# A change to a kernel

A Trainium2 kernel in Tile. Each change is traced through the code before it is run; then its result is given, and at the end why.

## The inputs

From the reference program:

~~~python
D_MODEL = 1024
BATCH = 1
SEQ = 512
DEPTH = 2
N_A_LAYERS = DEPTH // 2
N_B_LAYERS = DEPTH - N_A_LAYERS
EPS = 1e-6
GDN_HEADS = 6
GDN_DK = 128
GDN_DV = 128
GDN_QK_W = GDN_HEADS * GDN_DK
GDN_V_W = GDN_HEADS * GDN_DV
CONV_K = 4
CHUNK = 64
SWA_HEADS = 12
SWA_KV_HEADS = 2
SWA_DH = 64
SWA_GROUP = SWA_HEADS // SWA_KV_HEADS
SWA_Q_W = SWA_HEADS * SWA_DH
KV_W = SWA_KV_HEADS * SWA_DH
WINDOW = 128
SWA_BLOCK = 128
ROPE_THETA = 500000.0
ROT_DIM = SWA_DH // 4
MEM_LEN = 256
MEM_HEADS = 4
MEM_DH = 64
MEM_W = MEM_HEADS * MEM_DH
D_MIX = GDN_V_W + MEM_W
GDN_IN = 2 * GDN_QK_W + 2 * GDN_V_W + 2 * GDN_HEADS + MEM_W
SWA_IN = SWA_Q_W + MEM_W
D_FF = -(-8 * D_MODEL // (3 * 256)) * 256
kernel_name = "yoco_gdn_swa_sink_memory_trunk"
_drawn_inputs = setup_inputs
def setup_inputs(seed: int = 0) -> dict:
    key = jax.random.key(seed)
    ks = jax.random.split(key, 24)
    f32 = jnp.float32
    def dense(k, shape, fan_in):
        return jax.random.normal(k, shape, f32) * (fan_in ** -0.5)
    def gain(k, shape):
        return 1.0 + 0.02 * jax.random.normal(k, shape, f32)
    x = jax.random.normal(ks[0], (BATCH, SEQ, D_MODEL), f32)
    mem = jax.random.normal(ks[1], (BATCH, MEM_LEN, D_MODEL), f32)
    positions = (jnp.arange(SEQ, dtype=jnp.int32)[None, :]
                 + jax.random.randint(ks[2], (BATCH, 1), 0, 4096, dtype=jnp.int32))
    dt0 = jnp.exp(jax.random.uniform(ks[15], (N_A_LAYERS, GDN_HEADS), f32,
                                     math.log(1e-3), math.log(1e-1)))
    return {
        "x": x,
        "mem": mem,
        "positions": positions,
        "ln_mix": gain(ks[3], (DEPTH, D_MODEL)),
        "ln_ffn": gain(ks[4], (DEPTH, D_MODEL)),
        "ln_mem": gain(ks[5], (D_MODEL,)),
        "w_mem_kv": dense(ks[6], (DEPTH, D_MODEL, 2 * MEM_W), D_MODEL),
        "w_out": dense(ks[7], (DEPTH, D_MIX, D_MODEL), D_MIX),
        "w_gate_up": dense(ks[8], (DEPTH, D_MODEL, 2 * D_FF), D_MODEL),
        "w_down": dense(ks[9], (DEPTH, D_FF, D_MODEL), D_FF),
        "gdn_w_in": dense(ks[10], (N_A_LAYERS, D_MODEL, GDN_IN), D_MODEL),
        "gdn_conv": dense(ks[11], (N_A_LAYERS, CONV_K, 2 * GDN_QK_W + GDN_V_W), CONV_K),
        "gdn_A_log": jnp.log(jax.random.uniform(ks[12], (N_A_LAYERS, GDN_HEADS), f32, 1.0, 16.0)),
        "gdn_dt_bias": dt0 + jnp.log(-jnp.expm1(-dt0)),
        "gdn_norm": gain(ks[13], (N_A_LAYERS, GDN_DV)),
        "swa_w_q": dense(ks[14], (N_B_LAYERS, D_MODEL, SWA_IN), D_MODEL),
        "swa_sinks": 0.5 * jax.random.normal(ks[16], (N_B_LAYERS, SWA_HEADS), f32),
        "ln_kv": gain(ks[17], (D_MODEL,)),
        "w_kv": dense(ks[18], (D_MODEL, 2 * KV_W), D_MODEL),
        "ln_final": gain(ks[19], (D_MODEL,)),
    }
def setup_inputs(seed=0):
    import zlib
    import numpy as np
    out = dict(_drawn_inputs(seed))
    spreads = {}
    factors = {'ln_mix': 3.149,
     'ln_ffn': 2.978,
     'ln_mem': 8.0,
     'gdn_norm': 4.822,
     'swa_sinks': 47.444,
     'ln_kv': 8.0,
     'ln_final': 7.98}
    for name, (base, spread) in spreads.items():
        noise = np.random.default_rng([zlib.crc32(name.encode()), seed]).standard_normal(out[name].shape)
        drawn = base * np.exp(spread * noise) if base else spread * noise
        out[name] = jnp.asarray(drawn.astype(out[name].dtype))
    for name, factor in factors.items():
        out[name] = (out[name] * factor).astype(out[name].dtype)
    return out
~~~

## The kernel

This version passes the check below. Parts that the changes do not touch are left out, as marked.

~~~python
import math
from contextlib import ExitStack, contextmanager
import numpy as np
import concourse.bass as bass
import concourse.tile as tile
from concourse import mybir
F32 = mybir.dt.float32
F32R = mybir.dt.float32r
I32 = mybir.dt.int32
AF = mybir.ActivationFunctionType
ALU = mybir.AluOpType
AX = mybir.AxisListType
PSUM = bass.MemoryType.PSUM
DRAM = bass.MemoryType.DRAM
P = 128
T = 512
D = 1024
KD = D // P
H = 6
NC = 4
NH = H * NC
ML = 256
DFF = 2816
FT = DFF // P
EPS = 1e-6
NEG = -1e30
BASE = 32
NB = P // BASE
LN_EXP = "natural_log_exp_and_others"
SILU_SIN = "silu_and_others"
G_MIX, G_FFN, G_MEM, G_KV, G_FIN = (0, 8), (16, 24), 32, 40, 48
G_CONV = 56
G_GDN = G_CONV + 18 * 4
G_N = G_GDN + 1
C_ID, C_U, C_ONE, C_CAUS, C_BAND = 0, 128, 256, 384, 512
C_SEL, C_INV, C_SIGN = 768, 780, 781
C_N = 782
INV_FREQ = [float.fromhex(s) for s in (
    "0x1.0000000000000p+0", "0x1.8d275e0000000p-3", "0x1.3411900000000p-5", "0x1.ddee9c0000000p-8",
    "0x1.72ba440000000p-10", "0x1.1f91f00000000p-12", "0x1.be21880000000p-15", "0x1.5a0f4e0000000p-17")]
SHUFFLE = list(range(8, 16)) + list(range(8)) + list(range(16, 32))
def _pieces(value, bits, n):
    out = []
    for _ in range(n - 1):
        q = 2.0 ** (math.floor(math.log2(abs(value))) - bits + 1)
        p = math.floor(value / q) * q
        out.append(p)
        value -= p
    out.append(float(np.float32(value)))
    return out
def constants():
# ... lines 52 to 62 left out
    for p in range(P):
        if p % 64 < 16:
            c[p, C_INV] = INV_FREQ[p % 8]
            c[p, C_SIGN] = -1.0 if p % 64 < 8 else 1.0
    return c
class Builder:
    def __init__(self, tc, a):
        self.tc, self.nc, self.a = tc, tc.nc, a
        self.n = 0
        self.table, self.table_ins, self.table_users = None, None, []
    def t(self, pool, shape, dtype=F32, tag=None, bufs=None, name=None):
        self.n += 1
        nm = f"{name or tag}_{self.n}"
        kw = {}
        if tag is not None:
            kw["tag"] = tag
        if bufs is not None:
            kw["bufs"] = bufs
        return pool.tile(shape, dtype, name=nm, **kw)
    @contextmanager
    def banks(self, **bufs):
        with self.tc.tile_pool(name="ps", bufs=1, space=PSUM, reuse_waits="tile") as pool:
            self.pp, self.pbufs = pool, bufs
            yield
    def bank(self, tag, shape=(P, T)):
        return self.t(self.pp, list(shape), F32, tag, self.pbufs[tag])
    def nosync(self, ins, after):
        self.tc.add_manual_dep(
            ins, after.name,
            mybir.DependencyInfo(mybir.DependencyClass.NoSync, mybir.DependencyReason.DATA),
            reason="order of activations")
    def use(self, table):
        if self.table == table:
            return
        pre = self.nc.scalar.preload_act_table_set(table).ins
        if self.table_ins is not None:
            self.nosync(pre, self.table_ins)
        for u in self.table_users:
            self.nosync(pre, u)
        self.table, self.table_ins, self.table_users = table, pre, []
    def fn(self, out, in_, func, **kw):
        ins = self.nc.scalar.activation(out, in_, func, **kw).ins
        self.nosync(ins, self.table_ins)
        self.table_users.append(ins)
        return ins
    def copy(self, out, in_, **kw):
        self.copied = self.nc.scalar.activation(out, in_, AF.Copy, **kw).ins
    def square(self, out, in_):
        return self.nc.scalar.activation(out, in_, AF.Square).ins
    def mm(self, out, lhsT, rhs, start=True, stop=True):
        self.nc.tensor.matmul(out, lhsT, rhs, start=start, stop=stop)
    def tr(self, out, in_):
        k = in_.shape[0]
        self.nc.tensor.transpose(out, in_, self.ident[:k, :k])
    def tt(self, eng, out, a, b, op):
        return eng.tensor_tensor(out=out, in0=a, in1=b, op=op).ins
    def stt(self, out, in0, scalar, in1, op0, op1):
        self.nc.vector.scalar_tensor_tensor(out=out, in0=in0, scalar=scalar, in1=in1, op0=op0, op1=op1)
    def ts(self, out, in0, s1, op0, s2=None, op1=None):
        kw = {} if op1 is None else {"op1": op1}
        self.nc.vector.tensor_scalar(out=out, in0=in0, scalar1=s1, scalar2=s2, op0=op0, **kw)
    def pair(self, pool, tag=None, bufs=None):
        if tag is None:
            tag, bufs = "", KD
        return tuple(self.t(pool, [P, T], F32R, tag + p, bufs) for p in "hl")
    def split(self, src, hi, lo, eng=None):
        self.copy(hi, src)
        self.tt(eng or self.nc.vector, lo, src, hi.bitcast(F32), ALU.subtract)
    def split_gain(self, src, gain, hi, lo):
        self.copy(hi, src, scale=gain)
        self.stt(lo, src, gain, hi.bitcast(F32), ALU.mult, ALU.subtract)
    def load(self, src, pool=None, bufs=2):
        raw = self.t(pool or self.wpool, [P, D], F32, "wraw", bufs)[:, :src.shape[1]]
        self.nc.sync.dma_start(raw, src)
        return raw
    def weight(self, src, eng=None, raw=None, parts=1):
        raw = self.load(src) if raw is None else raw
        n = raw.shape[1]
        hi = self.t(self.wpool, [P, D], F32R, "whi", 3)[:, :n]
        lo = self.t(self.wpool, [P, D], F32R, "wlo", 3)[:, :n]
        for i in range(parts):
            s = slice(i * n // parts, (i + 1) * n // parts)
            self.split(raw[:, s], hi[:, s], lo[:, s], eng or self.weng)
        return hi, lo
    def mm3(self, ps, w, k, act, start, stop):
        (wh, wl), (ah, al) = w, act
        s = slice(k * P, (k + 1) * P)
        self.mm(ps, wh[:, s], ah, start, False)
        self.mm(ps, wh[:, s], al, False, False)
        self.mm(ps, wl[:, s], ah, False, stop)
    def project(self, src, acts, tag="pj", order=range(KD)):
        w = self.weight(src)
        ps = self.bank(tag)
        for n, k in enumerate(order):
            self.mm3(ps, w, k, acts[k], n == 0, n == KD - 1)
        return ps
    def rsqrt(self, out, in_, mean, eps=None):
        self.fn(out, in_, AF.Ln, scale=1.0 / mean, bias=self.eps if eps is None else eps)
        self.fn(out, out, AF.Exp, scale=-0.5)
    def rstd_of(self, tiles, pool, out, eng=None, after=None):
        acc = None
        for x in tiles:
            sq = self.t(pool, [P, x.shape[1]], F32, "sq", 4)
            ins = self.square(sq, x)
            if after is not None:
                self.nosync(ins, after)
            if acc is None:
                acc = sq
            else:
                nxt = self.t(pool, [P, x.shape[1]], F32, "sqa", 2)
                self.tt(eng or self.nc.vector, nxt, acc, sq, ALU.add)
                acc = nxt
        ps = self.bank("g")[:, :x.shape[1]]
        self.mm(ps, self.ones, acc)
        self.rsqrt(out, ps, D)
        return acc
    def build(self):
        tc, nc, a = self.tc, self.nc, self.a
        with ExitStack() as st:
            opened = lambda name, **kw: tc.tile_pool(name=name, bufs=1, reuse_waits="tile", **kw)
            pool = lambda name, **kw: st.enter_context(opened(name, **kw))
            cp = pool("const")
            self.wpool, self.apool = pool("w"), pool("acta")
            self.dpool = pool("scratch", space=DRAM)
            self.load_constants(cp)
            self.weng = nc.gpsimd
            with opened("layer0", side="right") as self.mpool:
                with self.banks(pj=3, g=2, sc=3):
                    with opened("early", side="right") as ep:
                        self.mem_and_norm(ep)
                        self.gates(ep)
                    with opened("gdn", side="right") as gp:
                        mix = self.gdn(gp)
                    self.bpool, xp = pool("actb"), pool("x")
                    self.x = [self.t(xp, [P, T], F32, f"x{k}") for k in range(KD)]
                    for k in range(KD):
                        nc.sync.dma_start(self.x[k], a["xT"][:, k, :])
                    self.rstd, self.cosT, self.sinT = (self.t(xp, [P, T], F32, n) for n in ("rstd", "cosT", "sinT"))
                    h = self.output(xp, 0, mix, self.bpool)
                with opened("ffn0", side="right") as fp, self.banks(pj=4, g=4):
                    self.ffn(fp, xp, 0, h, self.apool, rope=True)
            with self.banks(pj=2, g=2, pt=2, sc=2):
                with opened("swa", side="right") as sp:
                    mix = self.swa(sp)
                h = self.output(xp, 1, mix, self.apool)
            with opened("ffn1", side="right") as fp, self.banks(pj=4, g=4):
                self.ffn(fp, xp, 1, h, self.bpool)
                self.final(fp)
    def load_constants(self, cp):
        nc, a = self.nc, self.a
        c = self.t(cp, [P, C_N], F32, "consts")
        g = self.t(cp, [P, G_N], F32, "gains")
        s = self.t(cp, [P, 24], F32, "small")
        nc.sync.dma_start(g, a["gains"])
        self.consts, self.gains, self.small = c, g, s
        self.ident = c[:, C_ID:C_ID + P]
        self.U = c[:, C_U:C_U + P]
        self.ones = c[:, C_ONE:C_ONE + P]
        self.caus = c[:, C_CAUS:C_CAUS + P]
        self.band = c[:, C_BAND:C_BAND + 2 * P]
        self.one = c[:, C_ONE:C_ONE + 1]
        v = self.t(cp, [P, 2], F32, "eps")
        nc.vector.memset(v[:, 0:1], EPS)
        nc.vector.memset(v[:, 1:2], EPS * EPS * P)
        self.eps, self.epsq = v[:, 0:1], v[:, 1:2]
    def fetch_constants(self):
        self.nc.sync.dma_start(self.consts, self.a["consts"])
        self.nc.sync.dma_start(self.small, self.a["small"].partition_broadcast(P))
    def gain(self, base, k):
        return self.gains[:, base + k:base + k + 1]
    def mem_and_norm(self, ep):
        nc, a = self.nc, self.a
        mem = self.t(ep, [P, KD, ML], F32, "mem")
        x = self.t(ep, [P, KD, T], F32, "x")
        mh = self.t(ep, [P, KD, ML], F32R, "mh")
        ml = self.t(ep, [P, KD, ML], F32R, "ml")
        self.use(LN_EXP)
        early = lambda src: self.load(src, ep, 6)
        raw = [self.t(ep, [P, D], F32, "wraw", 6)]
        for k in range(0, KD, 2):
            nc.sync.dma_start(mem[:, k:k + 2, :], a["memT"][:, k:k + 2, :])
            if k < 4:
                s = slice(k // 2 * T, (k // 2 + 1) * T)
                nc.sync.dma_start(raw[0][:, s], a["wmk"][0, 0][:, s])
        raw += [early(s) for s in (a["wmk"][0, 1], a["wmv"][0, 0], a["wmv"][0, 1])]
        self.fetch_constants()
        for k in range(KD):
            self.split_gain(mem[:, k, :], self.gain(G_MEM, k), mh[:, k, :], ml[:, k, :])
        raw += [early(s) for s in (a["wmk"][1, 0], a["wmk"][1, 1])]
        nc.sync.dma_start(x[:, 0:2, :], a["xT"][:, 0:2, :])
        raw += [early(s) for s in (a["wmv"][1, 0], a["wmv"][1, 1])]
        for k in range(2, KD, 2):
            nc.sync.dma_start(x[:, k:k + 2, :], a["xT"][:, k:k + 2, :])
        self.kept = {}
        mr = self.t(ep, [P, ML], F32, "mr")
        mc = self.t(ep, [P, 2], F32, "mc")
        xr = self.xr = self.t(self.mpool, [P, T], F32, "xr")
        mem_stats = lambda after: self.memory_stats(ep, mem, mr, mc, after)
        def keys(layer):
            ps, ks = [], []
            for m in range(2):
                w = self.weight(None, nc.gpsimd if layer else nc.vector, raw[4 * layer + m], 1 if m + layer else 2)
                ps.append(self.bank("pj")[:, :ML])
                for k in range(KD):
                    self.mm3(ps[m], w, k, (mh[:, k, :], ml[:, k, :]), k == 0, k == KD - 1)
            if layer == 0:
                mem_stats(self.copied)
            for m in range(2):
                kt = self.t(ep, [P, ML], F32, "kt", 2)
                self.tt(nc.vector, kt, ps[m], mr, ALU.mult)
                hl = self.keep(kt, layer, "mk", m, ep)
                if layer == 0:
                    ks.append(self.stack_keys(self.mpool, *hl, f"ms{m}"))
            return ks
        def values(layer):
            vs = []
            w = [self.weight(None, (nc.vector, nc.gpsimd)[j], raw[4 * layer + 2 + j]) for j in range(2)]
            for j in range(2):
                ps = self.bank("pj")[:, :ML]
                s = slice(j * P, (j + 1) * P)
                for k in range(KD):
                    wh, wl = w[k // 4]
                    c = slice((k % 4) * ML, (k % 4 + 1) * ML)
                    self.mm(ps, mh[:, k, s], wh[:, c], k == 0, False)
                    self.mm(ps, ml[:, k, s], wh[:, c], False, False)
                    self.mm(ps, mh[:, k, s], wl[:, c], False, k == KD - 1)
                vt = self.t(ep, [P, ML], F32, "kt", 2)
                self.copy(vt, ps, scale=mc[:, j:j + 1])
                vs.append(self.keep(vt, layer, "mv", j, self.mpool))
            return vs
        def norm():
            self.h = []
            for k in range(KD):
                self.h.append(self.pair(self.apool))
                self.split_gain(x[:, k, :], self.gain(G_MIX[0], k), *self.h[k])
        self.memK = keys(0)
        self.memV = values(0)
        wab = self.t(ep, [P, KD, 12], F32, "wab")
        nc.sync.dma_start(wab, a["wab"])
        w = self.wab = self.t(ep, [P, KD, 64], F32R, "wabs")
        nc.gpsimd.memset(w.bitcast(F32), 0.0)
        self.copy(w[:, :, 0:12], wab)
        self.tt(nc.vector, w[:, :, 32:44], wab, w[:, :, 0:12].bitcast(F32), ALU.subtract)
        keys(1)
# ... lines 307 to 309 left out
    def memory_stats(self, ep, mem, mr, mc, after):
        acc = self.rstd_of([mem[:, k, :] for k in range(KD)], ep, mr, after=after)
        pc = self.bank("g")
        for j in range(2):
            self.mm(pc[:, j:j + 1], acc[:, j * P:(j + 1) * P], self.one)
        self.rsqrt(mc, pc[:, 0:2], D)
    def keep(self, src, layer, name, m, pool):
        if layer == 0:
            hl = [self.t(pool, [P, ML], F32R, f"{name}{m}{p}") for p in "hl"]
            self.split(src, *hl)
            return hl
        if m == 0:
            self.kept[name] = self.t(self.dpool, [P, 2, ML], F32, name)
        self.nc.sync.dma_start(self.kept[name][:, m, :], src)
    def fetch(self, sp, name, tag):
        src = self.t(sp, [P, 2 * ML], F32, tag, 2)
        self.nc.sync.dma_start(src, self.kept[name].rearrange("p m i -> p (m i)"))
        hl = [self.t(sp, [P, 2 * ML], F32R, name + p) for p in "hl"]
        self.split(src, *hl)
        return hl
    def gates(self, ep):
        nc, a = self.nc, self.a
        w = self.wab
        ps = self.bank("pj")[:64, :]
        for k in range(KD):
            hi, lo = self.h[k]
            self.mm(ps, w[:, k, :], hi, k == 0, False)
            self.mm(ps, w[:, k, :], lo, False, k == KD - 1)
        ab = self.t(ep, [64, T], F32, "ab")
        self.tt(nc.vector, ab, ps, self.xr[:64], ALU.mult)
        pt = self.bank("g")
        sel = self.consts[:64, C_SEL:C_SEL + 12]
        for c in range(NC):
            self.mm(pt[:, c * 12:(c + 1) * 12], ab[:, c * P:(c + 1) * P], sel)
        pv = pt[:, 0:48].rearrange("p (c e) -> p e c", e=12)
        z = self.t(ep, [P, 12, NC], F32, "z")
        self.copy(z[:, 0:H, :], pv[:, 0:H, :])
        self.tt(nc.vector, z[:, H:, :], pv[:, H:, :],
                self.small[:, 6:12].unsqueeze(2).to_broadcast([P, H, NC]), ALU.add)
        l = self.t(ep, [P, 12, NC], F32, "l")
        self.stt(l, z, -1.0, z, ALU.mult, ALU.max)
        self.fn(l, l, AF.Exp, scale=-1.0)
        self.fn(l, l, AF.Ln, bias=self.one)
        self.lnb = self.t(self.mpool, [P, H, NC], F32, "lnb")
        self.stt(self.lnb, z[:, 0:H, :], 0.0, l[:, 0:H, :], ALU.min, ALU.subtract)
        ea = self.t(ep, [P, H], F32, "ea")
        self.fn(ea, self.small[:, 0:6], AF.Exp)
        g = self.t(ep, [P, H, NC], F32, "gate")
        self.stt(g, z[:, H:, :], 0.0, l[:, H:, :], ALU.max, ALU.add)
        self.stt(g, g, -1.0, ea.unsqueeze(2).to_broadcast([P, H, NC]), ALU.mult, ALU.mult)
        g2 = g.rearrange("p h c -> p (h c)")
        pg = self.bank("g")
        self.mm(pg[:NH, 64:64 + P], g2, self.U)
        self.mm(pg[:, 0:NH], self.U, g2)
        self.mm(pg[:, NH:2 * NH], self.ones, g2)
        row = self.t(ep, [NH, P], F32, "row")
        self.copy(row, pg[:NH, 64:64 + P])
        dr = self.t(self.dpool, [1, NH * P], F32, "dr")
        nc.sync.dma_start(dr.rearrange("o (n i) -> (o n) i", i=P), row)
        self.dr = dr
        self.ngc = self.t(self.mpool, [P, NH], F32, "ngc")
# ... lines 371 to 376 left out
        self.glc = self.t(self.mpool, [P, NH], F32, "glc")
        self.tt(nc.vector, self.glc, pg[:, NH:2 * NH], self.ngc, ALU.add)
    def normed(self, m):
        ps = self.project(self.a["win"][m], self.h)
        self.tt(self.nc.vector, ps, ps, self.xr, ALU.mult)
        return ps
    def conv_tile(self, m, out):
        ps = self.normed(m)
        tap = lambda j: self.gains[:, G_CONV + 4 * m + j:G_CONV + 4 * m + j + 1]
        self.copy(out, ps, scale=tap(3))
        for j in (2, 1, 0):
            s = 3 - j
            self.stt(out[:, s:], ps[:, :T - s], tap(j), out[:, s:], ALU.mult, ALU.add)
        return out
    def gdn(self, gp):
# ... lines 392 to 399 left out
        DT = [self.t(gp, [P, NC, P], F32, f"DT{h}") for h in range(H)]
# ... lines 401 to 405 left out
        N = [every[:, h * NC:(h + 1) * NC, :] for h in range(H)]
# ... lines 407 to 477 left out
        AT = DT
# ... lines 479 to 490 left out
        S = [None] * H
# ... lines 492 to 522 left out
    def base_inverse(self, gp, base_in):
# ... lines 524 to 528 left out
        L = big(0)
        nc.sync.dma_start(L.rearrange("p a b -> p (a b)"), base_in.rearrange("n b e -> (n b) e"))
        X = big(1)
# ... lines 532 to 543 left out
        for nm, src in (("basex", X), ("basext", Xt)):
# ... lines 545 to 559 left out
    def solve(self, gp, h, N, X64, Tt):
        X = X64[:, h * NC:(h + 1) * NC, :]
        B = BASE
        part = lambda ps, a, w: ps[:, a * w * NC:(a + 1) * w * NC].rearrange("p (c m) -> p c m", c=NC)
        ps = self.bank("sc")
# ... lines 565 to 578 left out
        ps = self.bank("sc")
        B = 2 * BASE
# ... lines 581 to 589 left out
    def scan_step(self, gp, h, c, S, kn, Tt, kg, vt, qg, AT, br):
        nc = self.nc
        i = h * NC + c
        s = slice(c * P, (c + 1) * P)
        ps = self.bank("sc", [P, 4, P])
        if S is None:
            R = vt[:, c, :]
        else:
            self.mm(ps[:, 0, :], kn[:, s], S)
            R = self.t(gp, [P, P], F32, "R", 3)
            self.stt(R, ps[:, 0, :], self.negc[:, i:i + 1], vt[:, c, :], ALU.mult, ALU.add)
        self.mm(ps[:, 1, :], Tt[:, c, :], R)
        v = self.t(gp, [P, P], F32, "vn", 3)
        self.copy(v, ps[:, 1, :], scale=br[:, c:c + 1])
        new = None
        if c < NC - 1:
            self.mm(ps[:, 3, :], kg[:, c, :], v)
            new = self.t(gp, [P, P], F32, "S", 6)
            if S is None:
                self.nc.vector.tensor_copy(new, ps[:, 3, :])
            else:
                self.stt(new, S, self.egl[:, i:i + 1], ps[:, 3, :], ALU.mult, ALU.add)
        if S is not None:
            self.mm(ps[:, 2, :], S, qg[:, c, :], True, False)
        self.mm(ps[:, 2, :], v, AT[:, c, :], S is None, True)
        self.copy(qg[:, c, :], ps[:, 2, :])
        return new
    def stack_queries(self, pool, hi, lo, tags=("qs0", "qs1")):
        out = [self.t(pool, [P, T], F32R, t, 3) for t in tags]
        for b in range(2):
            r = slice(64 * b, 64 * b + 64)
            o = slice(64 - 64 * b, 128 - 64 * b)
            self.nc.sync.dma_start(out[b][r].bitcast(F32), hi[r].bitcast(F32))
            self.nc.sync.dma_start(out[b][o].bitcast(F32), lo[r].bitcast(F32))
        return out
    def stack_keys(self, pool, hi, lo, name):
        out = []
        for b in range(2):
            r = slice(64 * b, 64 * b + 64)
            two = []
            for p, src in enumerate((hi, lo)):
                n = src.shape[1]
                d = self.t(pool, [P, n], F32R, f"{name}{b}{p}")
                for o in (slice(0, 64), slice(64, 128)):
                    self.nc.sync.dma_start(d[o].bitcast(F32), src[r].bitcast(F32))
                two.append(d)
            out.append(two)
        return out
    def attention(self, pool, q, kk, vv, m, out, sinks=None):
        nc = self.nc
        win = sinks is not None
        bufs = 2 if "pt" in self.pbufs else 1
        sm = [self.t(pool, [P, 2, 2, 2 * P], F32, "sm", 2 * bufs) for _ in range(2)]
        sm = [t[:, n] for t in sm for n in range(2)]
# ... lines 644 to 646 left out
        for n0 in range(0, NC, 2):
            for b in range(2):
                ps = self.bank("g", [P, 2, 2 * P])
                for n in (n0, n0 + 1):
                    ks = slice((n - 1) * P if n else 0, (n + 1) * P) if win else slice(0, ML)
                    c0 = P if win and n == 0 else 0
                    qs = slice(n * P, (n + 1) * P)
                    o = ps[:, n - n0, c0:]
                    self.mm(o, q[b][:, qs], kk[b][0][:, ks], True, False)
                    self.mm(o, q[b][:, qs], kk[b][1][:, ks], False, True)
                i = b * NC + n0
                if win:
                    for n in (n0, n0 + 1):
                        c0 = 0 if n else P
                        nc.vector.tensor_tensor_reduce(
                            out=sm[n][:, b, c0:], in0=ps[:, n - n0, c0:], in1=self.band[:, c0:], scale=1.0,
                            scalar=NEG, op0=ALU.add, op1=ALU.max, accum_out=mx[:, b * NC + n:b * NC + n + 1])
                else:
                    nc.vector.tensor_reduce(out=mx[:, i:i + 2], in_=ps, op=ALU.max, axis=AX.X)
                    self.ts(nm[:, i:i + 2], mx[:, i:i + 2], -0.125, ALU.mult)
                    for n in (n0, n0 + 1):
                        i = b * NC + n
                        self.fn(sm[n][:, b, :], ps[:, n - n0, :], AF.Exp, scale=0.125, bias=nm[:, i:i + 1],
                                accum_out=den[:, i:i + 1])
        if win:
            sk = sinks.unsqueeze(2).to_broadcast([P, 2, NC])
            v4 = lambda ap: ap.rearrange("p (b n) -> p b n", b=2)
            self.stt(v4(mx), v4(mx), 0.125, sk, ALU.mult, ALU.max)
            self.ts(nm, mx, -1.0, ALU.mult)
            es = self.t(pool, [P, 2 * NC], F32, "es", 2)
            self.tt(nc.vector, v4(es), v4(nm), sk, ALU.add)
            self.fn(es, es, AF.Exp)
            for n in range(NC):
                c0 = 0 if n else P
                for b in range(2):
                    i = b * NC + n
                    self.fn(sm[n][:, b, c0:], sm[n][:, b, c0:], AF.Exp, scale=0.125, bias=nm[:, i:i + 1],
                            accum_out=den[:, i:i + 1])
            self.tt(nc.vector, den, den, es, ALU.add)
        nc.vector.reciprocal(den, den)
        po = []
        for n in range(NC):
            if n % 2 == 0:
                po.append(self.bank("sc"))
            c0 = P if win and n == 0 else 0
            w = 2 * P - c0
            p = sm[n][:, :, c0:]
            dn = den.rearrange("p (b n) -> p n b", b=2)[:, n, :]
            if n % 2:
                for b in range(2):
                    self.copy(p[:, b], p[:, b], scale=dn[:, b:b + 1])
            else:
                self.tt(nc.gpsimd, p, p, dn.unsqueeze(2).to_broadcast([P, 2, w]), ALU.mult)
            pt = self.bank("pt" if "pt" in self.pbufs else "g", [P, 2, 2, P])
            k0 = c0 // P
            for j in range(k0, 2):
                for b in range(2):
                    self.tr(pt[:, j, b, :], sm[n][:, b, j * P:(j + 1) * P])
            th = self.t(pool, [P, 2, 2, P], F32R, "pth", bufs)
            tl = self.t(pool, [P, 2, 2, P], F32R, "ptl", bufs)
            self.copy(th[:, k0:], pt[:, k0:])
            self.tt(nc.vector, tl[:, k0:], pt[:, k0:], th[:, k0:].bitcast(F32), ALU.subtract)
            o = po[n // 2][:, (n % 2) * 2 * P:(n % 2 + 1) * 2 * P]
            for j in range(k0, 2):
                if win:
                    vh, vl = (x[:, n - 1 + j, :] for x in vv)
                else:
                    vh, vl = (x[:, m * P:(m + 1) * P] for x in vv[j])
                fh = th[:, j].rearrange("p b q -> p (b q)")
                fl = tl[:, j].rearrange("p b q -> p (b q)")
                self.mm(o, vh, fh, j == k0, False)
                self.mm(o, vh, fl, False, False)
                self.mm(o, vl, fh, False, j == 1)
        oh, ol = out
        for half in range(2):
            for b in range(2):
                r = slice(64 * b, 64 * b + 64)
                src = po[half][r].rearrange("p (n b q) -> p n b q", n=2, b=2)[:, :, b, :]
                c = slice(half * 2 * P, (half + 1) * 2 * P)
                hi = oh[r, c].rearrange("p (n q) -> p n q", n=2)
                self.copy(hi, src)
                self.tt(nc.vector, ol[r, c].rearrange("p (n q) -> p n q", n=2), src, hi.bitcast(F32), ALU.subtract)
    def output(self, xp, layer, mix, hpool):
        nc, a = self.nc, self.a
        self.weng = nc.vector
        h = []
        self.acc = None
        for m in range(KD):
            ps = self.project(a["wout"][layer, m], mix, ("pj", "pj", "g", "g")[m % 4],
                              (6, 7, 0, 1, 2, 3, 4, 5))
            self.tt(nc.vector, self.x[m], ps, self.x[m], ALU.add)
            hl = self.pair(hpool)
            self.split_gain(self.x[m], self.gain(G_FFN[layer], m), *hl)
            h.append(hl)
            self.acc = self.accumulate(xp, self.acc, self.x[m], m)
        return h
    def ffn(self, fp, xp, layer, h, apool, rope=False):
        nc, a = self.nc, self.a
        acc = self.acc
        half = FT // 2
        for f0 in (0, half):
            acts = []
            for f in range(f0, f0 + half):
                pg = self.project(a["wgu"][layer, 2 * f], h, "pj")
                pu = self.project(a["wgu"][layer, 2 * f + 1], h, "g")
                if f == 0:
                    self.rstd_from(acc)
                    self.use(SILU_SIN)
                g = self.t(fp, [P, T], F32, "fg", 2)
                self.tt(nc.vector, g, pg, self.rstd, ALU.mult)
                self.fn(g, g, AF.Silu)
                self.tt(nc.gpsimd, g, g, self.rstd, ALU.mult)
                u = self.t(fp, [P, T], F32, "fu", 2)
                self.tt(nc.vector, u, pu, g, ALU.mult)
                hl = self.pair(apool) if f - f0 < KD else self.pair(fp, f"ac{f - f0}")
                self.split(u, *hl)
                acts.append(hl)
                if rope and f == 4:
                    self.rope_tables(fp)
            self.acc = None
            for m in range(KD):
                ps = self.bank("pj")
                for j, n in ((0, 6), (6, 5)):
                    c = (f0 + j) * P
                    w = self.weight(a["wdn"][layer, m][:, c:c + n * P])
                    for k in range(n):
                        self.mm3(ps, w, k, acts[j + k], j + k == 0, j + k == half - 1)
                self.tt(nc.vector, self.x[m], ps, self.x[m], ALU.add)
                if f0:
                    self.acc = self.accumulate(xp, self.acc, self.x[m], m)
    def rstd_from(self, acc):
        self.use(LN_EXP)
        ps = self.bank("g")
        self.mm(ps, self.ones, acc)
        self.rsqrt(self.rstd, ps, D)
    def accumulate(self, pool, acc, x, m):
        sq = self.t(pool, [P, T], F32, "sq", 2)
        self.square(sq, x)
        if acc is None:
            return sq
        nxt = self.t(pool, [P, T], F32, "sqa", 2)
        self.tt(self.nc.vector if m > 4 else self.nc.gpsimd, nxt, acc, sq, ALU.add)
        return nxt
    def rope_tables(self, pool):
        nc, a = self.nc, self.a
        pi = self.t(pool, [P, T], I32, "rpi")
        nc.sync.dma_start(pi, a["positions"].partition_broadcast(P))
        r = self.t(pool, [P, T], F32, "rr")
        n = self.t(pool, [P, T], F32, "rn")
        nc.vector.tensor_copy(r, pi)
        self.ts(r, r, self.consts[:, C_INV:C_INV + 1], ALU.mult)
        magic = 1.5 * 2.0 ** 23
        for turn in (2 * math.pi * 4096, 2 * math.pi):
            self.ts(n, r, float(np.float32(1.0 / turn)), ALU.mult, magic, ALU.add)
            self.ts(n, n, -magic, ALU.add)
            for part in _pieces(turn, 7, 5):
                self.stt(r, n, -part, r, ALU.mult, ALU.add)
        self.ts(r, r, math.pi * (1 - 1e-7), ALU.min, -math.pi * (1 - 1e-7), ALU.max)
        sn = self.t(pool, [P, T], F32, "rsn")
        self.fn(sn, r, AF.Sin)
        self.ts(self.sinT, sn, self.consts[:, C_SIGN:C_SIGN + 1], ALU.mult)
        self.ts(r, r, math.pi / 2, ALU.add)
        self.ts(n, r, math.pi, ALU.is_gt, -2 * math.pi, ALU.mult)
        self.tt(nc.vector, r, r, n, ALU.add)
        self.ts(r, r, math.pi * (1 - 1e-7), ALU.min, -math.pi * (1 - 1e-7), ALU.max)
        self.fn(self.cosT, r, AF.Sin)
    def rope(self, pool, ps, hi, lo):
        nc = self.nc
        q = self.t(pool, [P, T], F32, "rq", 2)
        s = self.t(pool, [P, T], F32, "rs", 2)
        nc.vector.stream_shuffle(s, ps, SHUFFLE)
        self.tt(nc.vector, q, ps, self.cosT, ALU.mult)
        self.tt(nc.vector, s, s, self.sinT, ALU.mult)
        self.tt(nc.vector, q, q, s, ALU.add)
        self.split(q, hi, lo)
    def swa(self, sp):
        nc, a = self.nc, self.a
        self.weng = nc.gpsimd
        part = lambda t, m: t[:, m * ML:(m + 1) * ML]
        memK = self.stack_keys(sp, *self.fetch(sp, "mk", "rq"), "ms")
        memK = [[[part(t, m) for t in two] for two in memK] for m in range(2)]
# ... lines 828 to 830 left out
        for t, base, pool in ((h, G_MIX[1], self.apool), (hk, G_KV, self.bpool)):
            for k in range(KD):
                t.append(self.pair(pool))
                self.split_gain(self.x[k], self.gain(base, k), *t[k])
        sinks = self.small[:, 12:24].rearrange("p (b t) -> p t b", b=2)
        kk, vv = [], []
        def queries(t):
            ps = self.project(a["wq"][t], h)
            if len(qs) == 0:
                self.rstd_from(self.acc)
                for table in (self.cosT, self.sinT):
                    self.tt(nc.vector, table, table, self.rstd, ALU.mult)
            q = self.pair(sp, "q", 1)
            if t < 6:
                self.rope(sp, ps, *q)
            else:
                n = self.t(sp, [P, T], F32, "rq", 2)
                self.tt(nc.vector, n, ps, self.rstd, ALU.mult)
                self.split(n, *q)
            qs[t] = self.stack_queries(sp, *q)
        def keys():
            k = self.pair(sp, "q", 1)
            self.rope(sp, self.project(a["wkv"][0], hk), *k)
            kk.extend(self.stack_keys(sp, *k, "ks"))
        def values():
            ps = self.project(a["wkv"][1], hk)
            v = self.t(sp, [P, T], F32, "rs", 2)
            self.tt(nc.vector, v, ps, self.rstd, ALU.mult)
            vv.append(v)
        def transpose_values():
            v = vv.pop()
            pt = self.bank("g")
            for c in range(NC):
                self.tr(pt[:, c * P:(c + 1) * P], v[:, c * P:(c + 1) * P])
            hl = [self.t(sp, [P, NC, P], F32R, n) for n in ("vh", "vl")]
            flat = lambda ap: ap.rearrange("p c i -> p (c i)")
            self.copy(flat(hl[0]), pt)
            self.tt(nc.vector, flat(hl[1]), pt, flat(hl[0]).bitcast(F32), ALU.subtract)
            vv.extend(hl)
        def attend(t):
            mix[t] = self.pair(self.bpool)
            if t < 6:
                self.attention(sp, qs[t], kk, vv, t, mix[t], sinks[:, t, :])
            else:
                self.attention(sp, qs[t], memK[t - 6], memV, t - 6, mix[t])
        queries(6)
        queries(7)
        keys()
        values()
        attend(6)
        transpose_values()
        queries(0)
        attend(7)
        for t in range(6):
            if t < 5:
                queries(t + 1)
            attend(t)
        return [mix[t] for t in range(KD)]
    def final(self, fp):
        nc = self.nc
        self.rstd_from(self.acc)
        for k in range(KD):
            o = self.t(fp, [P, T], F32, f"fin{k}")
            if k % 3 == 2:
                self.copy(o, self.x[k], scale=self.gain(G_FIN, k))
                self.tt(nc.gpsimd, o, o, self.rstd, ALU.mult)
            else:
                self.stt(o, self.x[k], self.gain(G_FIN, k), self.rstd, ALU.mult, ALU.mult)
            nc.sync.dma_start(self.a["out"][k * P:(k + 1) * P, :], o)
def layout(i):
    f = lambda n: np.ascontiguousarray(i[n])
    cols = lambda v: v.reshape(-1, P).T
    def tiles(w, order=None):
        k, m = w.shape
        t = w.reshape(k // P, P, m // P, P).transpose(2, 1, 0, 3).reshape(m // P, P, k)
        return np.ascontiguousarray(t if order is None else t[order])
    x, mem = f("x")[0], f("mem")[0]
    rows = lambda v: np.ascontiguousarray(v.T.reshape(KD, P, -1).transpose(1, 0, 2))
    mix, ffn = f("ln_mix"), f("ln_ffn")
    conv = f("gdn_conv")[0].reshape(4, 18, P).transpose(2, 1, 0).reshape(P, 72)
    gains = np.concatenate(
        [cols(mix[0]), cols(mix[1]), cols(ffn[0]), cols(ffn[1]), cols(f("ln_mem")), cols(f("ln_kv")),
         cols(f("ln_final")), conv, f("gdn_norm")[0][:, None]], axis=1)
    win = f("gdn_w_in")[0]
    ab = win[:, 3072:3084]
    wmkv = f("w_mem_kv")
    wq = f("swa_w_q")[0]
    heads = [j for t in range(6) for j in (t, t + 6)]
    q = wq[:, :768].reshape(D, 12, 64)[:, heads].reshape(D, 768)
    wo = f("w_out")
    o1 = np.concatenate([wo[1][:768].reshape(12, 64, D)[heads].reshape(768, D), wo[1][768:]])
    gu = f("w_gate_up")
    pair = [j for t in range(FT) for j in (t, FT + t)]
    return {
        "xT": rows(x), "memT": rows(mem), "positions": f("positions"), "gains": np.ascontiguousarray(gains),
        "small": np.concatenate([f("gdn_A_log"), f("gdn_dt_bias"), f("swa_sinks")], axis=1),
        "win": tiles(np.concatenate([win[:, :3072], win[:, 3084:]], axis=1)),
        "wab": np.ascontiguousarray(ab.reshape(KD, P, 12).transpose(1, 0, 2)),
        "wmk": np.stack([tiles(w[:, :256]) for w in wmkv]),
        "wmv": np.stack([w[:, 256:].reshape(2, 4, P, 256).transpose(0, 2, 1, 3).reshape(2, P, D) for w in wmkv]),
        "wout": np.stack([tiles(wo[0]), tiles(o1)]),
        "wgu": np.stack([tiles(w, pair) for w in gu]),
        "wdn": np.stack([tiles(w) for w in f("w_down")]),
        "wkv": tiles(f("w_kv")),
        "wq": tiles(np.concatenate([q, wq[:, 768:]], axis=1)),
        "consts": constants(),
    }
def kernel(**inputs):
    import concourse.bacc as bacc
    from concourse.bass_utils import run_bass_kernel_spmd
    arrays = layout({k: np.asarray(v) for k, v in inputs.items()})
    nc = bacc.Bacc("TRN2", target_bir_lowering=False, num_devices=1)
    aps = {n: nc.dram_tensor(f"in_{n}", v.shape, mybir.dt.from_np(v.dtype), kind="ExternalInput").ap()
           for n, v in arrays.items()}
    aps["out"] = nc.dram_tensor("out_0_dram", (D, T), F32, kind="ExternalOutput").ap()
    with tile.TileContext(nc) as tc:
        Builder(tc, aps).build()
    r = run_bass_kernel_spmd(nc, [{f"in_{n}": v for n, v in arrays.items()}], core_ids=[0])
    return np.ascontiguousarray(r.results[0]["out_0_dram"].T).reshape(1, T, D)
~~~

## The check

Each version is built for the chip and then run in the instruction-level simulator with its race detector on. The run must end, and the outputs must be finite and agree with the reference within bounds. A version can fail by a data race, a semaphore race, a deadlock, NaN or inf, wrong values, a read of memory that it has not written, or a refusal by the build. The simulator fills memory that was never written with NaN and refuses most reads of bytes that still belong to an earlier tile. Tile gives a tile its slot at its first write; tiles of one tag take their slots in the order in which the code first writes them, while other ready work may be reordered; a deadlock over slots is found when the kernel is built.

## Change 1, to the kernel above

~~~diff
--- before.py
+++ after.py
@@ -135,11 +135,11 @@
         raw = self.t(pool or self.wpool, [P, D], F32, "wraw", bufs)[:, :src.shape[1]]
         self.nc.sync.dma_start(raw, src)
         return raw
-    def weight(self, src, eng=None, raw=None, parts=1):
+    def weight(self, src, eng=None, raw=None, parts=1, pool=None):
         raw = self.load(src) if raw is None else raw
         n = raw.shape[1]
-        hi = self.t(self.wpool, [P, D], F32R, "whi", 3)[:, :n]
-        lo = self.t(self.wpool, [P, D], F32R, "wlo", 3)[:, :n]
+        hi = self.t(pool or self.wpool, [P, D], F32R, "whi", 3)[:, :n]
+        lo = self.t(pool or self.wpool, [P, D], F32R, "wlo", 3)[:, :n]
         for i in range(parts):
             s = slice(i * n // parts, (i + 1) * n // parts)
             self.split(raw[:, s], hi[:, s], lo[:, s], eng or self.weng)
@@ -207,7 +207,6 @@
                 h = self.output(xp, 1, mix, self.apool)
             with opened("ffn1", side="right") as fp, self.banks(pj=4, g=4):
                 self.ffn(fp, xp, 1, h, self.bpool)
-                self.final(fp)
     def load_constants(self, cp):
         nc, a = self.nc, self.a
         c = self.t(cp, [P, C_N], F32, "consts")
@@ -764,27 +763,41 @@
                 if rope and f == 4:
                     self.rope_tables(fp)
             self.acc = None
-            for m in range(KD):
+            tail = KD - 2 if f0 and layer else KD
+            down = lambda m, j, n, **kw: self.weight(a["wdn"][layer, m][:, (f0 + j) * P:(f0 + j + n) * P], **kw)
+            for m in range(tail):
                 ps = self.bank("pj")
                 for j, n in ((0, 6), (6, 5)):
-                    c = (f0 + j) * P
-                    w = self.weight(a["wdn"][layer, m][:, c:c + n * P])
+                    w = down(m, j, n)
                     for k in range(n):
                         self.mm3(ps, w, k, acts[j + k], j + k == 0, j + k == half - 1)
                 self.tt(nc.vector, self.x[m], ps, self.x[m], ALU.add)
                 if f0:
                     self.acc = self.accumulate(xp, self.acc, self.x[m], m)
-    def rstd_from(self, acc):
+        if tail < KD:
+            w = {m: [down(m, j, n, pool=fp if m == KD - 1 and tail < KD - 1 else None) for j, n in ((0, 6), (6, 5))] for m in range(tail, KD)}
+            for t in (slice(0, T // 2), slice(T // 2, T)):
+                acc = self.acc[:, t]
+                for m in range(tail, KD):
+                    ps = self.bank("pj")[:, :T // 2]
+                    for k in range(half):
+                        self.mm3(ps, w[m][k // 6], k % 6, [x[:, t] for x in acts[k]], k == 0, k == half - 1)
+                    x = self.x[m][:, t]
+                    self.tt(nc.vector, x, ps, x, ALU.add)
+                    acc = self.accumulate(xp, acc, x, m)
+                self.final(fp, acc, t)
+    def rstd_from(self, acc, t=slice(0, T)):
         self.use(LN_EXP)
-        ps = self.bank("g")
+        ps = self.bank("g")[:, t]
         self.mm(ps, self.ones, acc)
-        self.rsqrt(self.rstd, ps, D)
+        self.rsqrt(self.rstd[:, t], ps, D)
     def accumulate(self, pool, acc, x, m):
-        sq = self.t(pool, [P, T], F32, "sq", 2)
+        n = x.shape[1]
+        sq = self.t(pool, [P, T], F32, "sq", 2)[:, :n]
         self.square(sq, x)
         if acc is None:
             return sq
-        nxt = self.t(pool, [P, T], F32, "sqa", 2)
+        nxt = self.t(pool, [P, T], F32, "sqa", 2)[:, :n]
         self.tt(self.nc.vector if m > 4 else self.nc.gpsimd, nxt, acc, sq, ALU.add)
         return nxt
     def rope_tables(self, pool):
@@ -886,17 +899,21 @@
                 queries(t + 1)
             attend(t)
         return [mix[t] for t in range(KD)]
-    def final(self, fp):
+    def final(self, fp, acc, t):
         nc = self.nc
-        self.rstd_from(self.acc)
-        for k in range(KD):
-            o = self.t(fp, [P, T], F32, f"fin{k}")
-            if k % 3 == 2:
-                self.copy(o, self.x[k], scale=self.gain(G_FIN, k))
-                self.tt(nc.gpsimd, o, o, self.rstd, ALU.mult)
-            else:
-                self.stt(o, self.x[k], self.gain(G_FIN, k), self.rstd, ALU.mult, ALU.mult)
-            nc.sync.dma_start(self.a["out"][k * P:(k + 1) * P, :], o)
+        self.rstd_from(acc, t)
+        r = self.rstd[:, t]
+        rows = self.a["out"].rearrange("(k p) t -> p k t", p=P)
+        for k0 in range(0, KD, 2):
+            o = self.t(fp, [P, 2, T // 2], F32, f"fin{k0}", 2)
+            for k in (k0, k0 + 1):
+                x, y = self.x[k][:, t], o[:, k - k0, :]
+                if k0 == 4:
+                    self.copy(y, x, scale=self.gain(G_FIN, k))
+                    self.tt(nc.gpsimd, y, y, r, ALU.mult)
+                else:
+                    self.stt(y, x, self.gain(G_FIN, k), r, ALU.mult, ALU.mult)
+            nc.sync.dma_start(rows[:, k0:k0 + 2, t], o)
 def layout(i):
     f = lambda n: np.ascontiguousarray(i[n])
     cols = lambda v: v.reshape(-1, P).T
~~~

### Trace

1. The diff, in order.
   - `weight`: gains `pool=None`; tags `whi` and `wlo` (3 slots, 4 KiB each) may come from another pool.
   - `build`: the call `self.final(fp)` goes.
   - `ffn`: `tail` and `down` are new; the down loop stops at `tail`; a block for the remaining `m` runs per column half `t`, on `pj` banks, `self.x`, `self.acc`, and the `sq`/`sqa` tags of `xp`.
   - `rstd_from`: takes a slice `t`; touches a `g` bank and `self.rstd[:, t]`.
   - `accumulate`: `sq` and `sqa` tiles are still `[P, T]`, 2 slots each, now sliced to `n` columns.
   - `final`: takes `acc, t`; tags `fin0`, `fin2`, `fin4`, `fin6`, 2 slots of `[P, 2, T // 2]`; output through a rearranged view.

2. `weight` and `down`. With `layer` = 1 and `f0` = 11, `tail` = 6; in the other three passes through the down loop `tail` = 8 and the new block is skipped. For m = 6, `pool=None`, so two `whi` and two `wlo` go to `wpool`, 2 of 3 slots. For m = 7, `tail < KD - 1` is 6 < 7, so `fp` gives two of its own 3. Would holding four weight pairs through both halves starve the slots? After the dict is built no further weight is requested, and at most two of any one ring are held. The earlier pairs of m = 5 are released by their matmuls, which precede in code. No starvation here.

3. Weight indexing. `down(m, 0, 6)` reads columns 11·128 = 1408 to 2176, and `down(m, 6, 5)` reads 2176 to 2816, the end of `DFF`. In the block, `w[m][k // 6]` with `k % 6`: k = 0 gives piece 0 chunk 0; k = 5 gives piece 0 chunk 5; k = 6 gives piece 1 chunk 0; k = 10 gives piece 1 chunk 4. `start` is at k = 0 and `stop` at k = 10. Each chunk meets the matching `acts[k]`, as before.

4. Space in the last phase, per partition. The constants are about 3.7 KiB; `w` is 8 + 12 + 12 = 32 KiB; `acta` and `actb` are 32 KiB each (8 slots of h and l); `x` is 16 + 6 + 4 + 4 = 30 KiB. That makes about 130 KiB. `fp` holds `fg` 4, `fu` 4, three `ac` pairs 12, `fin` 4·2·2 = 16, and the new `whi`/`wlo` 24, so 60 KiB. The total of about 190 KiB stays below the roughly 208 KiB usable that the Trainium skill gives for trn2's SBUF, with more than 5 KiB to spare.

5. PSUM and matmul legality. `self.bank("pj")[:, :T // 2]` is 256 fp32 columns of one bank, and `rstd_from` uses columns 0–255 or 256–511 of a `g` bank. Each tile is 2 KiB, one bank; 4 + 4 tiles fill the 8 banks. Each group starts with its own `start` in its own bank. The operands `x[:, t]` are F32R pairs and `acc` is F32 against `self.ones`, both sides F32. Legal.

6. The `sqa` ring, `bufs` 2, in `xp`. `return sq` is taken only when `acc is None`, that is at m = 0. In the `tail` loop m = 1 to 5 each make one `nxt`. Each addition reads the previous `sqa` and writes the next, so two slots alternate; at m = 3, for instance, the tile of m = 1 has already had its last reader, the addition of m = 2. After m = 5, `self.acc` is a `sqa` tile; call it A. It holds one of the two slots.

7. The block, first half. `acc = self.acc[:, t]` with columns 0–255. At m = 6, `accumulate` writes `sq`, then a new `nxt`, B, from A's left half. B takes the second slot, freed when the tile of m = 4 was read into A. At m = 7 it asks for another `nxt`, C, with inputs B and `sq`. Can C find a slot? The candidates are A's and B's.

8. B's slot: the instruction that reads B is the one that writes C, so B cannot be released before C's first write.

9. A's slot: is A finished after B? The second trip of the loop runs `acc = self.acc[:, t]` again with columns 256–511, and `self.acc` was not reassigned in the block (only local `acc` was). At m = 6 of that trip, `self.tt(..., nxt, acc, sq, ALU.add)` reads A's right half and writes D, another `sqa` tile. So A's last accessor is the instruction that writes D.

10. Could D go ahead of C, so that A frees? Tiles of one tag are first written in the code's order, and D comes after C. D would in any case need a slot while A and B hold both. So C waits for A's release, A's release waits for D's addition, and D waits behind C. The slice `[:, :n]` does not help, since the allocated tile is `[P, T]` and a slot is released as a whole after all its accessors. The chain from `output`, another user of the ring, ended with `rstd_from(acc)` at f = 0, so its release does not bear on this.

11. The `sq` ring: each `sq` is read by its own addition only, two slots suffice, except that the one of C waits with C. It adds no cycle of its own.

12. `final`. `o` is written in full for both `k` before the DMA; `rows[:, k0:k0+2, t]` covers 2·128 rows by 256 columns, and four groups times two halves cover 1024 by 512. `k0 == 4` puts the Copy on ScalarE and the product on GpSimd, in SBUF only. `fin` rings have 2 slots for two trips. `self.use(LN_EXP)` switches once; the second call returns at once. `self.rstd[:, t]` is overwritten after the earlier readers of `rstd`, an order Tile tracks. No fault in this part.

13. Weighing. Space, PSUM, indices and the output view close. The one fault is the two-slot `sqa` ring: A is kept alive across both halves while B and C of the first half need two more tiles, three live at once. It does not depend on schedule or data, and it is met while slots are assigned at build time, before any simulation. The forecast is a deadlock over slots.

Verdict before the run: it deadlocks (chance of passing: 3 in 100).

### Result

The version deadlocked.

~~~text
DeadlockException: Deadlock detected!
Tile sqa_1836_9841 (needed by I-9842, InstTensorTensor from kernel.py::118) is waiting for a slot of tag 'sqa' of pool 'x' (bufs=2); all of that tag's slots are held by sqa_1818_9739, sqa_1833_9802.
Tile sq_1846_9940 (needed by I-9941, InstActivation from kernel.py::111) is waiting for a slot of tag 'sq' of pool 'x' (bufs=2); all of that tag's slots are held by sq_1835_9839, sq_1843_9901.
If the tiles on a line above must be live at the same time, raise bufs= for their tag or give some of them another tag.
  line 963, in kernel: with tile.TileContext(nc) as tc:
~~~

## Trying a fix

Steps 7 to 10 found this: `sqa_1818` is A, `sqa_1833` is B, and waiting `sqa_1836` is C. `sq_1846` is stuck behind C: `sq_1835` feeds C and `sq_1843` feeds D. The block's sums need slots apart from A's; `fp` serves this phase alone.

~~~diff
--- before.py
+++ after.py
@@ -785,5 +785,5 @@
                     x = self.x[m][:, t]
                     self.tt(nc.vector, x, ps, x, ALU.add)
-                    acc = self.accumulate(xp, acc, x, m)
+                    acc = self.accumulate(fp, acc, x, m)
                 self.final(fp, acc, t)
     def rstd_from(self, acc, t=slice(0, T)):
~~~

A stays in `xp`. In `fp`, B and C fill the two `sqa` slots; D takes B's slot after C's addition, and E takes C's after the first `rstd_from` matmul, so no cycle remains. Each `sq` is read by its own addition. Two tags of two 2 KiB slots add 8 KiB: step 4's 190 KiB becomes about 198, below 208. The main risk is a second fault behind the build failure. Chance of passing: 90 in 100.

The patched version passed the check.

The run confirms that separate `sq` and `sqa` rings in `fp` remove the build deadlock and that the patched kernel passes the check; it was not run on a chip. The patch cures the fault for the check and keeps the whole change, with both column halves and both row tiles. It gives up 8 KiB of `fp`. The pass shows that the pools fit, but does not confirm the 198 KiB total itself.

## Why change 1 failed

The deciding rule: a slot is released only after all accessors of its tile, so an addition that reads one `sqa` tile and first writes another needs a further slot; with A kept for the second half, A, B and C must be live at once in a ring of two slots. Before the change, a single chain over m kept it harmless: each `sqa` tile of pool `x` had one reader, the next addition or the closing `rstd_from` matmul, and no column half returned to an older sum.

On a chip. The build stops while the instructions are being ordered, so no program exists and nothing reaches a chip.

The trace in hindsight. The trace's forecast of a deadlock was right, and steps 7 to 10 decided it. Step 11 rightly says that the `sq` ring adds no cycle of its own; the message still lists a blocked `sq` tile, as a consequence. Step 6's "Each addition reads the previous `sqa`" and step 11's "is read by its own addition only" do not hold at the start of the loop, where the addition of m = 1 reads the `sq` of m = 0; this has no bearing on the fault. The build of the patched version shows that the last phase fits with the 8 KiB that the patch adds to step 4's count, without confirming each term of it. No finding rested on left-out lines.

To carry over. When a loop is split into column halves that each restart from the same accumulator tile, count the tiles of that tag alive across both halves against `bufs`, including the shared start tile until its last reader.
